# A change to a kernel

A Trainium2 kernel in raw Bass. Each change is traced through the code before it is run; then its result is given, and at the end why.

## The inputs

From the reference program:

~~~python
D_MODEL = 2048
BATCH = 1
SEQ = 256
DEPTH = 2
CHUNK = 64
N_META = 16
Q_BLOCK = 128
N_MIXERS = 2
RMS_EPS = 1e-6
DA_HEADS = 8
DA_HEAD_DIM = D_MODEL // (2 * DA_HEADS)
DA_V_DIM = 2 * DA_HEAD_DIM
ROPE_THETA = 500000.0
ROPE_DIM = DA_HEAD_DIM // 4
POOL_WINDOWS = (2, 4, 8, 16)
POOL_GROUPS = len(POOL_WINDOWS)
POOL_GROUP_DIM = D_MODEL // POOL_GROUPS
N_ATTN_LAYERS = (DEPTH + 1) // 2
N_POOL_LAYERS = DEPTH // 2
DEPTH_2 = 1
PLE_DIM = 256
NORM_EPS = 1e-6
RW_HEADS = 16
RW_HEAD_DIM = 64
RW_WIDTH = RW_HEADS * RW_HEAD_DIM
RW_DECAY_LORA = 64
RW_A_LORA = 64
RW_GATE_LORA = 160
RW_GN_EPS = 64e-5
RW_COLS = 3 * RW_WIDTH + RW_DECAY_LORA + RW_A_LORA + RW_GATE_LORA
RW_SPLITS = (RW_WIDTH, 2 * RW_WIDTH, 3 * RW_WIDTH, 3 * RW_WIDTH + RW_DECAY_LORA, 3 * RW_WIDTH + RW_DECAY_LORA + RW_A_LORA)
MLA_HEADS = 8
MLA_Q_RANK = 512
MLA_KV_RANK = 512
MLA_NOPE = 128
MLA_ROPE = 64
MLA_V = 128
MLA_COLS = MLA_Q_RANK + MLA_KV_RANK + MLA_ROPE
ROPE_BASE = 10000.0
D_FF = 5632
def setup_inputs(seed=0):
    out = dict(first_inputs(seed))
    for name, value in second_inputs(seed + 1).items():
        if name != "x":
            out[name + "_2"] = value
    return out
def setup_inputs(seed=0):
    import zlib
    import numpy as np
    out = dict(_drawn_inputs(seed))
    spreads = {}
    factors = {'pre_mix_norm_2': 2.904,
     'rw_w2_2': 8.0,
     'rw_k_k_2': 7.636,
     'rw_lnx_w_2': 35.959,
     'rw_lnx_b_2': 36.711,
     'mla_q_norm_2': 8.0,
     'mla_kv_norm_2': 8.0,
     'post_mix_norm_2': 5.35,
     'pre_ffn_norm_2': 4.68,
     'conv_b_2': 4.758,
     'post_ffn_norm_2': 22.845,
     'ple_norm_2': 30.396}
    for name, (base, spread) in spreads.items():
        noise = np.random.default_rng([zlib.crc32(name.encode()), seed]).standard_normal(out[name].shape)
        drawn = base * np.exp(spread * noise) if base else spread * noise
        out[name] = __import__('jax').numpy.asarray(drawn.astype(out[name].dtype))
    for name, factor in factors.items():
        out[name] = (out[name] * factor).astype(out[name].dtype)
    return out
~~~

## The kernel

This version passes the check below. Parts that the changes do not touch are left out, as marked.

~~~python
from contextlib import ExitStack
import math
import numpy as np
import concourse.bass as bass
from concourse import mybir
F32 = mybir.dt.float32
F32R = mybir.dt.float32r
I32 = mybir.dt.int32
ALU = mybir.AluOpType
ACT = mybir.ActivationFunctionType
AX = mybir.AxisListType
P = 128
D = 2048
META = 16
SEQ = 256
ROWS = META + SEQ
KT = D // P
# ... lines 18 to 22 left out
HEAD_V = 256
# ... lines 24 to 27 left out
RW_N = 64
# ... lines 29 to 32 left out
MLA_SCALE = 192 ** -0.5
# ... lines 34 to 43 left out
PARAMS_OF = [
    ("pre0", 16), ("pre1", 16), ("post0", 16), ("post1", 16), ("subln", 2), ("lam", 4), ("pool_scale", 16),
# ... lines 46 to 49 left out
PARAM, N_PARAMS = {}, 0
# ... lines 51 to 53 left out
CONSTS_OF = [("ident", 128), ("ones", 128), ("head_ones", 128)]
CONSTS_FIRST = [("rope_cos", ROWS), ("rope_sin", ROWS)]
CONSTS_RW = [("before", 64), ("upto", 64), ("after", 64), ("eye", 64), ("level0_t", 64)] + [
    (f"level{n}", 64) for n in range(6)] + [("head_sel", 40), ("centre", 128)]
def columns(table):
    at, n = {}, 0
    for name, count in table:
        at[name] = (n, n + count)
        n += count
    return at, n
def stage_consts():
    def fill(table, parts):
        at, n = columns(table)
# ... lines 67 to 72 left out
    base = fill(CONSTS_OF, {"ident": np.eye(P), "ones": np.ones((P, P)), "head_ones": head})
# ... lines 74 to 79 left out
    parts = {"before": i < t, "upto": i <= t, "after": i > t, "eye": i == t}
# ... lines 81 to 87 left out
def at(value, i, step):
    return value if i is None else i * step + value
class Steps:
    def __init__(self, engine, sem):
        self.engine, self.sem, self.n, self.turn, self.per = engine, sem, 0, None, 0
# ... lines 93 to 104 left out
class Chip:
    def __init__(self, nc, ctx):
# ... lines 107 to 111 left out
        self.xa = [self.sb(ctx, f"xa_{x}", [P, KT, ROWS], F32R) for x in ("hi", "lo")]
# ... lines 113 to 117 left out
        self.ps = ctx.enter_context(nc.psum_tensor("banks", [P, 8, 512], F32))
# ... lines 119 to 125 left out
    def const(self, name):
        a, b = columns(CONSTS_OF)[0][name]
        return self.consts[:, a:b]
    def param(self, name, k, rows=P):
        return self.params[0:rows, PARAM[name] + k:PARAM[name] + k + 1]
def wide(table, n):
    return table.unsqueeze(1).to_broadcast([P, n, table.shape[1]])
# ... lines 133 to 147 left out
def products(c, pe, n, x, tiles, outs, cols, first, last, i=None, step=0, ready=None, each=False, before=None, halves=(0, 1), used=True, single=None):
    w_hi, w_lo = c.w_hi[n % RAW], c.w_lo[n % RAW]
    x_hi, x_lo = x
    for half in halves:
        pe.wait_ge(c.sem("lo_done"), at(2 * n + half + 1, i, 2 * step))
        pair = tiles[2 * half:2 * half + 2]
        if single and half == 0:
            (k, tile), pair = pair[0], pair[1:]
            pe.wait_ge(c.sem("x_hi_ready"), KT * single + 1)
            for j, out in outs:
                a = slice(j * P, j * P + P)
                pe.matmul(out, w_hi[:, k, a], x_hi[:, tile, cols], start=True, stop=False)
                pe.matmul(out, w_lo[:, k, a], x_hi[:, tile, cols], start=False, stop=False)
            pe.wait_ge(c.sem("x_one"), single)
            for j, out in outs:
                pe.matmul(out, w_hi[:, k, j * P:j * P + P], x_lo[:, tile, cols], start=False, stop=False)
        if ready is not None:
            pe.wait_ge(c.sem("x_ready"), ready + half + 1)
        for j, out in outs:
            if before and j in before and half == halves[0]:
                before[j]()
            for k, tile in pair:
                a = slice(j * P, j * P + P)
                begin, end = first and k == tiles[0][0], last and k == tiles[-1][0]
                pe.matmul(out, w_hi[:, k, a], x_hi[:, tile, cols], start=begin, stop=False)
                pe.matmul(out, w_hi[:, k, a], x_lo[:, tile, cols], start=False, stop=False)
                done = pe.matmul(out, w_lo[:, k, a], x_hi[:, tile, cols], start=False, stop=end)
            if each and half and j < 3:
                done.then_inc(c.sem("tile_done"), 1)
    if used:
        done.then_inc(c.sem("slot_used"), 1)
def banks(c, half, length):
    return [(j, c.ps[:, 4 * half + j, 0:length]) for j in range(4)]
# ... lines 181 to 202 left out
def kept_products(c, pe, tiles):
    for _ in range(tiles):
# ... lines 205 to 213 left out
        pe.matmul(out, w_hi, c.xa[0][:, k, BOTH], start=k == 0, stop=False)
        pe.matmul(out, w_hi, c.xa[1][:, k, BOTH], start=False, stop=False)
        m = pe.matmul(out, w_lo, c.xa[0][:, k, BOTH], start=False, stop=k == KT - 1)
# ... lines 217 to 219 left out
def kept_take(c, dve, t, g):
# ... lines 221 to 223 left out
    dve.tensor_tensor(c.h[:, g, 0:SEQ], c.ps[:, 6 + g % 2, 0:SEQ], t["rs"][:, BOTH], ALU.mult).then_inc(c.sem("gate_kept"), 1)
def sum_squares(c, pe, acc, bank, cols, ready, value, done):
    pe.wait_ge(ready, value)
    n = cols.stop - cols.start
    for j in range(4):
        m = pe.matmul(c.ps[:, bank, 0:n], c.const("ones"), acc[:, j, cols], start=j == 0, stop=j == 3)
    m.then_inc(done, 1)
def root(c, act, bank, out, cols, ready, value, done, width=D, eps="eps", at=0):
    act.wait_ge(ready, value)
    act.activation(out[:, cols], c.ps[:, bank, at:at + cols.stop - cols.start], ACT.Sqrt,
                   bias=c.eps[eps], scale=1.0 / width).then_inc(done, 1)
def begin_dve(c, dve, st, cols, g_pre):
    def low(q):
        for k in range(2 * q, 2 * q + 2):
            dve.wait_ge(c.sem("x_hi_ready"), k + 1)
            m = dve.scalar_tensor_tensor(out=c.xa[1][:, k, cols], in0=c.h[:, k, cols], scalar=c.param(g_pre, k),
                                         in1=c.xa[0][:, k, cols].bitcast(F32), op0=ALU.mult, op1=ALU.subtract)
# ... lines 241 to 254 left out
def begin_act(c, act, cols, g_pre):
    def operand(kg):
        act.wait_ge(c.sem(f"h_in{kg}"), 16)
        for q in range(2 * kg, 2 * kg + 2):
            for k in range(2 * q, 2 * q + 2):
                act.activation(c.xa[0][:, k, cols], c.h[:, k, cols], ACT.Copy, scale=c.param(g_pre, k)).then_inc(c.sem("x_hi_ready"), 1)
# ... lines 261 to 263 left out
    act.copy(c.small[:, 4:5], c.eps["eps"])
# ... lines 265 to 282 left out
def boundary_dve(c, dve, st, t, b, norm, cols, g_pre, between, gained=None):
    dve.wait_ge(c.sem("root_done"), norm + 1)
    st.did(dve.reciprocal(t["rs"][:, cols], t["sd"][:, cols]))
    done = PAIRS * (b - 1)
    def scaled(q):
# ... lines 288 to 290 left out
        dve.tensor_tensor(yq, yq, wide(t["rs"][:, cols], 2), ALU.mult).then_inc(c.sem("y_scaled"), 1)
    def scaled_one(k):
        if gained is not None:
            dve.wait_ge(c.sem("y_gained"), gained + k + 1)
        return dve.tensor_tensor(c.y[:, k, cols], c.y[:, k, cols], t["rs"][:, cols], ALU.mult)
    def updated_one(k, done_by):
        dve.tensor_tensor(c.h[:, k, cols], c.h[:, k, cols], c.y[:, k, cols], ALU.add).then_inc(c.sem(done_by), 1)
    def low_one(k, done_by):
        dve.wait_ge(c.sem("x_hi_ready"), KT * b + k + 1)
        if g_pre is None:
            m = dve.tensor_tensor(c.xa[1][:, k, cols], c.h[:, k, cols], c.xa[0][:, k, cols].bitcast(F32), ALU.subtract)
        else:
            m = dve.scalar_tensor_tensor(out=c.xa[1][:, k, cols], in0=c.h[:, k, cols], scalar=c.param(g_pre, k),
                                         in1=c.xa[0][:, k, cols].bitcast(F32), op0=ALU.mult, op1=ALU.subtract)
# ... lines 305 to 310 left out
    def low(q):
        if g_pre is None:
            pair = slice(2 * q, 2 * q + 2)
            dve.wait_ge(c.sem("x_hi_ready"), KT * b + 2 * q + 2)
            dve.tensor_tensor(c.xa[1][:, pair, cols], c.h[:, pair, cols], c.xa[0][:, pair, cols].bitcast(F32),
# ... lines 316 to 346 left out
def boundary_act(c, act, b, cols, g_pre, between):
    for q in range(PAIRS):
        for k in range(2 * q, 2 * q + 2):
# ... lines 350 to 353 left out
            if g_pre is None:
                m = act.copy(c.xa[0][:, k, cols], c.h[:, k, cols])
            else:
                m = act.activation(c.xa[0][:, k, cols], c.h[:, k, cols], ACT.Copy, scale=c.param(g_pre, k))
# ... lines 358 to 367 left out
def h_sums_pe(c, pe, cols, squares):
    pe.wait_ge(c.sem("squares_ready"), squares)
    for bank, a, part in spare(cols):
        m = pe.matmul(c.ps[:, bank, a:a + part.stop - part.start], c.const("ones"), c.y[:, 0, part], start=True, stop=True)
    m.then_inc(c.sem("stats_done"), 1)
def pre_root_act(c, act, t, norm, cols):
    act.wait_ge(c.sem("stats_done"), norm + 1)
    for bank, a, part in spare(cols):
        m = act.activation(t["sd"][:, part], c.ps[:, bank, a:a + part.stop - part.start], ACT.Sqrt, bias=c.eps["eps"], scale=1.0 / D)
    m.then_inc(c.sem("root_done"), 1)
def pre_root_dve(c, dve, st, t, norm, cols):
    dve.wait_ge(c.sem("root_done"), norm + 1)
    st.did(dve.reciprocal(t["rs"][:, cols], t["sd"][:, cols]))
# ... lines 381 to 384 left out
def first_two_pe(c, pe, n0, x, b, cols, squares, chunks):
    keep_busy(c, pe, 8, c.consts, 1)
    for slot, m in enumerate(FIRST_TWO):
# ... lines 388 to 390 left out
        outs, part = chunks[half]
        products(c, pe, n0 + slot, x, [(k, 4 * s + k) for k in range(4)], outs, part, s == 0, s == 3,
                 ready=None if half else x_before(b) + 2 * s, single=b if m == 0 else None)
Y_SQUARED, Y_ADDED = 7, 4
def y_sums_begin_pe(c, pe, t, base, cols, bank, a):
    pe.wait_ge(c.sem("y_added"), Y_ADDED * (base // 4) + (3 if base == 12 else 4))
    for j in range(2 if base == 12 else 1):
        pe.matmul(c.ps[:, bank, a:a + cols.stop - cols.start], c.const("ones"), t["acc"][:, j, cols], start=j == 0, stop=False)
def y_sums_end_pe(c, pe, t, base, cols, bank, a):
    for j in range(4):
        pe.wait_ge(c.sem("y_squared"), Y_SQUARED * (base // 4) + 3 + j + 1)
        m = pe.matmul(c.ps[:, bank, a:a + cols.stop - cols.start], c.const("ones"), t["sq"][:, j, cols], start=False, stop=j == 3)
    m.then_inc(c.sem("stats_done"), 1)
def y_stage_pe(c, pe, t, n0, x, cols, base, wait_x=None, ready=None, second=None, chunks=range(4)):
    for chunk in chunks:
        if chunk == 1 and second:
            second()
        if chunk >= 2:
            pe.wait_ge(c.sem("y_taken"), base + chunk - 1)
        for s in range(4):
# ... lines 411 to 415 left out
            products(c, pe, n0 + 4 * chunk + s, x, [(k, 4 * s + k) for k in range(4)],
                     banks(c, chunk % 2, cols.stop - cols.start), cols, s == 0, s == 3,
                     ready=None if ready is None or chunk else ready + 2 * s, each=chunk == s == 3,
                     single=ready // PAIRS if ready is not None and chunk == s == 0 else None)
    y_sums_end_pe(c, pe, t, base, cols, 0, 0)
def gained(c, act, chunk, j, cols, g_post, src):
    k = 4 * chunk + j
    return act.activation(c.y[:, k, cols], src, ACT.Copy, scale=c.param(g_post, k))
def sqrt_table(c, act):
    act.activation(c.small[:, 5:6], c.small[:, 4:5], ACT.Sqrt)
def y_take_act(c, act, chunk, done, cols, base, t, g_post):
    n, half = cols.stop - cols.start, 4 * (chunk % 2)
    bank = lambda j: c.ps[:, half + j, 0:n]
# ... lines 429 to 463 left out
def y_stage_split(c, split, take, n0, begun=2, first=4):
    for m in range(begun, 18):
# ... lines 466 to 469 left out
        elif m == first + 1:
            take(0, n0 + first)
        elif m % 4 == 1 and m > 5:
            take((m - 5) // 4, n0 + m - 1)
BLOCKS = [(0, 0, 16, 16), (1, 0, 64, 80), (1, 64, 128, 144), (2, 0, 64, 208), (2, 64, 128, 272)]
QUERIES = [(0, 16), (16, 144), (144, 272)]
# ... lines 476 to 481 stand in the diff
    def part(kg):
        ks = slice(4 * kg, 4 * kg + 4)
        sp.dma_start(c.h[:, ks], a["h0"][:, ks]).then_inc(c.sem(f"h_in{kg}"), 16)
    slot(0)
    sp.dma_start(c.params[:], a["params"]).then_inc(c.sem("params_in"), 16)
    part(0)
    part(1)
    slot(1)
    part(2)
    part(3)
# ... lines 492 to 495 left out
def attn_pe(c, t, pe):
    ps, S = c.ps, c.sem
# ... lines 498 to 503 left out
    def out_slot(slot, s, half, js, **how):
        pe.wait_ge(S("z_lo_ready"), 2 * s + 2)
        outs = banks(c, half, ROWS)
        products(c, pe, FIRST_SLOT["attn_out"] + slot, c.xb, [(k, 4 * s + k) for k in range(4)], [outs[j] for j in js],
                 slice(0, ROWS), s == 0, False, **how)
    G_FIRST = (2, 3, 0, 1)
    def values():
        for j in range(2):
            for kb, (a, b) in enumerate(SEEN_BY):
                m = pe.matmul(ps[:, 6 + j, a:b], t["vn"][:, kb, j * P:j * P + P], t["at"][:, kb, a:b],
                              start=kb == 0, stop=kb == 2)
        m.then_inc(S("values_done"), 1)
# ... lines 516 to 531 stand in the diff
                tiles = [(k, 4 * s + k) for k in range(4)]
                if h == 0 and s == 3:
                    products(c, pe, 3, c.xa, tiles, outs, slice(0, ROWS), False, False, ready=6, halves=(0,), used=False)
                    begin_sums()
# ... lines 536 to 546 stand in the diff
            scores(h)
        if old:
            if not cur:
                w("at_ready", h - 1)
# ... lines 551 to 560 stand in the diff
        if h > HEADS:
            out_slot(3, 0, 1, (0, 1), used=False)
            w("o_ready", h - 1)
            out_slot(3, 0, 1, (2,), used=False)
        if old:
            if cur:
# ... lines 567 to 569 left out
            for j in range(tiles):
                m = pe.matmul(ps[:, 5 if cur else 7, 0:ROWS], c.const("ones"), t["osq"][:, j, :], start=j == 0, stop=j == tiles - 1)
# ... lines 572 to 576 left out
            w("oroot_done", h - 1)
            out_slot(3, 0, 1, (3,))
            out_slot(4, 1, 1, (3,))
        if cur:
            w("a_ready", h)
            if old:
# ... lines 583 to 588 stand in the diff
            pe.transpose(ps[:, 7, 0:128], a[:, 1, P:2 * P], idt)
# ... lines 590 to 597 stand in the diff
            out_slot(2, 2, 0, (2, 3), halves=(1,))
    head(0, None, True, False, False)
    head(1, None, True, True, False)
    with pe.Fori(0, HEADS - 2) as i:
        head(2, i, True, True, True)
    head(HEADS, None, False, True, True)
    head(HEADS + 1, None, False, False, True)
def attn_act(c, t, act):
    ps, S = c.ps, c.sem
    begin_act(c, act, slice(0, ROWS), "pre0")
    def head(h, i, proj, cur, old):
        n = 8 * h
        w = lambda sem, v: act.wait_ge(S(sem), at(v, i, 1))
        sp = lambda s: split_hi(c, act, n + s, i, 8)
        if proj:
            if h:
                sp(2)
# ... lines 615 to 621 stand in the diff
            sp(2)
        if cur:
            if h == 1:
                act.wait_ge(S("lam_steps"), 3)
                act.activation(t["lam"][:, 2:4], t["lam"][:, 6:8], ACT.Exp).then_inc(S("lam_steps"), 1)
            w("negmax_ready", h)
            if old:
                w("a_ready", h - 1)
            for comp in range(2):
                if comp and proj:
                    sp(6)
                for q, a, b, keys in BLOCKS:
                    s = SCORES_AT[q]
                    m = act.activation(t["p"][a:b, comp, q, 0:keys], ps[a:b, 4 + comp, s:s + keys], ACT.Exp,
                                       bias=t["st"][a:b, 6 + 3 * comp + q:7 + 3 * comp + q], scale=SCALE,
# ... lines 637 to 649 left out
        if old:
            w("osum_done", h - 1)
            act.activation(t["so"][:], ps[:, 5 if cur else 7, 0:ROWS], ACT.Sqrt, bias=c.eps["eps"],
                           scale=1.0 / HEAD_V).then_inc(S("oroot_done"), 1)
# ... lines 654 to 660 left out
        if proj:
            if not cur:
                sp(9)
            w("g_ready", h + 1)
            g = c.y[:, bass.ds(at(2 * h, i, 2), 2), :]
            act.activation(g, g, ACT.Silu).then_inc(S("gate_ready"), 1)
        if old:
            w("z_ready", h - 1)
            act.copy(c.xb[0][:, bass.ds(at(2 * h - 4, i, 2), 2), :], t["o"][:]).then_inc(S("z_hi_ready"), 1)
# ... lines 670 to 675 left out
def attn_pool(c, t, pool, st):
    S = c.sem
# ... lines 678 to 680 left out
    pool.memset(t["vt"][:], 0.0)
    pool.memset(t["st"][:, 12:18], 1.0)
    pool.memset(t["st"][:, 0:12], 0.0).then_inc(S("zeros"), 1)
def attn_dve(c, t, dve, st):
    ps, S = c.ps, c.sem
# ... lines 686 to 689 left out
    lam = c.params[:, PARAM["lam"]:PARAM["lam"] + 4].rearrange("p (a b) -> p a b", b=2)
    dve.tensor_tensor(t["lam"][:, 0:2], lam[:, :, 0], lam[:, :, 1], ALU.mult).then_inc(S("lam_steps"), 1)
# ... lines 692 to 701 left out
        q = t["qk"][0:32, j:j + 2, :]
        dve.tensor_tensor(t["osq"][0:32], q, wide32(cos, 2), ALU.mult)
        st.did(dve.stream_shuffle(t["rot"][0:32], q, swap))
        st.did(dve.tensor_tensor(t["rot"][0:32], t["rot"][0:32], wide32(sin, 2), ALU.mult))
        return dve.tensor_tensor(q, t["osq"][0:32], t["rot"][0:32], ALU.add)
    def head(h, i, proj, cur, old):
# ... lines 708 to 713 stand in the diff
                sp(3)
            sp(4)
            if h == 0:
# ... lines 717 to 723 stand in the diff
            dve.tensor_tensor(t["qk"][:], ps[:, 0:4, 0:ROWS], wide(t["rs"][:], 4), ALU.mult).then_inc(S("keys_taken"), 1)
            w("keys_taken", h + 1)
            sp(5)
        elif cur:
            sp(2)
            w("scores_done", h)
# ... lines 730 to 748 left out
        if cur:
            if h == 1:
                dve.wait_ge(S("lam_steps"), 4)
                st.did(dve.scalar_tensor_tensor(out=t["lam"][:, 4:5], in0=t["lam"][:, 2:3], scalar=LAM_INIT,
                                                in1=t["lam"][:, 3:4], op0=ALU.add, op1=ALU.subtract))
            w("probs_ready", h)
            st.did(dve.reciprocal(t["st"][:, 18:24], t["st"][:, 12:18]))
            st.did(dve.tensor_scalar(t["st"][:, 21:24], t["st"][:, 21:24], t["lam"][:, 4:5], None, ALU.mult))
# ... lines 757 to 761 left out
                                             in1=t["p"][:, 1, q, :], op0=ALU.mult, op1=ALU.subtract)
            m.then_inc(S("a_ready"), 1)
        if proj:
            sp(8)
            if old:
                dve.wait_ge(S("osq_ready"), at(2 * (h - 1) - 1, i, 2))
                dve.tensor_tensor(t["osq"][:, 0, :], t["osq"][:, 0, :], t["osq"][:, 1, :], ALU.add).then_inc(S("osq_ready"), 1)
# ... lines 769 to 782 stand in the diff
            dve.tensor_copy(t["vn"][:, 0:2, :], ps[:, 4, :].rearrange("p (b n) -> p b n", b=2)).then_inc(S("vn_ready"), 1)
        if old:
            w("oroot_done", h - 1)
            st.did(dve.reciprocal(t["ro"][:], t["so"][:]))
            w("o_ready", h - 1)
            st.did(dve.tensor_tensor(t["o"][:], t["o"][:], wide(t["ro"][:], 2), ALU.mult))
            w("gate_ready", h - 1)
            for j in range(2):
                m = dve.scalar_tensor_tensor(out=t["o"][:, j, :], in0=t["o"][:, j, :], scalar=t["gain"][:, j:j + 1],
                                             in1=c.y[:, bass.ds(at(2 * h - 4 + j, i, 2), 1), :].rearrange("p a r -> p (a r)"),
# ... lines 793 to 796 left out
            zs = bass.ds(at(2 * h - 4, i, 2), 2)
# ... lines 798 to 809 left out
def mid_pe(c, t, pe):
    S = c.sem
# ... lines 812 to 815 left out
    products(c, pe, n0 + 5, c.xb, t4(3), banks(c, 0, ROWS), R, False, True)
    products(c, pe, n0 + 6, c.xb, t4(2), banks(c, 1, ROWS), R, False, False)
    products(c, pe, n0 + 7, c.xb, t4(3), banks(c, 1, ROWS), R, False, True)
    y_stage_pe(c, pe, t, n0, c.xb, R, 0, chunks=(2, 3))
    n0 = FIRST_SLOT["pool_in"]
    first_two_pe(c, pe, n0, c.xa, 1, R, 2, [(banks(c, g, ROWS - POOL_FROM[g]), slice(POOL_FROM[g], ROWS)) for g in range(2)])
    def chunk(n, half, free, cols, i=None):
        pe.wait_ge(S("pool_in_taken"), at(free, i, 2))
        for s in range(4):
            products(c, pe, n + s, c.xa, [(k, 4 * s + k) for k in range(4)], banks(c, half, cols.stop - cols.start), cols,
# ... lines 826 to 831 left out
    for g in range(4):
        pe.wait_ge(S("pool_in_taken" if g < 2 else "pooled_done"), 7 + g if g < 2 else g - 1)
        pe.wait_ge(S("mixed_ready"), g + 1)
        products(c, pe, FIRST_SLOT["pool_group"] + g, c.xb, [(k, 4 * g + k) for k in range(4)],
                 banks(c, g % 2, SEQ), BOTH, True, True)
    n0 = FIRST_SLOT["pool_out"]
    pe.wait_ge(S("pooled_done"), 3)
    y_stage_pe(c, pe, t, n0, c.xa, BOTH, 4, lambda s: pe.wait_ge(S("pooled_ready"), s + 1))
MIXED_AT = {8: 0, 11: 1, 15: 2, 20: 3}
POOL_FROM = [ROWS - SEQ - width for width in POOL_WINDOWS]
def mid_act(c, t, act):
    S = c.sem
# ... lines 844 to 846 left out
    root(c, act, 0, t["sd"], R, S("stats_done"), 2, S("root_done"))
# ... lines 848 to 868 left out
    for g in range(4):
        split_hi(c, act, n0 + 34 + g)
        act.wait_ge(S("pooled_done"), g + 1)
        act.copy(c.xa[0][:, 4 * g:4 * g + 4, BOTH], t["tmp"][:, :, BOTH]).then_inc(S("pooled_hi"), 1)
    n0 = FIRST_SLOT["pool_out"]
    y_stage_split(c, lambda n: split_hi(c, act, n), lambda chunk, n: y_take_act(c, act, chunk, n, BOTH, 4, t, "post1"), n0)
    root(c, act, 0, t["sd"], BOTH, S("stats_done"), 4, S("root_done"))
# ... lines 876 to 878 left out
    S = c.sem
# ... lines 880 to 896 left out
def mid_dve(c, t, dve, st):
    S, ps = c.sem, c.ps
# ... lines 899 to 907 left out
    for m in range(4, 34):
# ... lines 909 to 913 left out
        if m % 4 == 1 and m > 5 or m == 6:
# ... lines 915 to 920 left out
            dve.tensor_tensor(out, ps[:, 4 * (chunk % 2):4 * (chunk % 2) + 4, 0:cols.stop - cols.start], wide(t["rs"][:, cols], 4),
# ... lines 922 to 931 left out
    for g in range(4):
# ... lines 933 to 942 left out
        dve.tensor_tensor(c.xa[1][:, 4 * g:4 * g + 4, BOTH], t["tmp"][:, :, BOTH], c.xa[0][:, 4 * g:4 * g + 4, BOTH].bitcast(F32),
# ... lines 944 to 952 left out
def angles_begin_dve(c, t, dve, st):
# ... lines 954 to 960 left out
    for part in parts:
        st.did(dve.scalar_tensor_tensor(out=x[:], in0=turns[:], scalar=-part, in1=x[:], op0=ALU.mult, op1=ALU.add))
# ... lines 963 to 969 left out
def shifted(c, dve, st, t, half, tiles, mu, mu_at, out, taken, split=None, behind=None):
    z = t["zp"]
    dve.memset(z[:, :, 0:1], 0.0)
    turn = c.turns[taken] = c.turns.get(taken, 0) + 1
    dve.tensor_tensor(z[:, 0:tiles, 1:257], c.ps[:, 4 * half:4 * half + tiles, 0:SEQ], wide(t["rs"][:, BOTH], tiles),
# ... lines 975 to 993 left out
def norm_back(c, pe, t, src, count):
    pe.wait_ge(c.sem("norm_inverted"), count)
    for j in range(4):
        for p in range(2):
            spread = c.const("ident")[0:32, 2 * j + p:2 * j + p + 1].to_broadcast([32, 64])
# ... lines 999 to 1001 left out
def rw_pe(c, t, pe):
    ps, S = c.ps, c.sem
    first_two_pe(c, pe, FIRST_SLOT["rw_down"], c.xa, 2, BOTH, 3, [(banks(c, 0, SEQ)[:3], BOTH), (banks(c, 1, SEQ), BOTH)])
    t4 = lambda s: [(k, 4 * s + k) for k in range(4)]
    ones = c.const("head_ones")
    at_, cuts = [slice(0, 64), slice(64, 128)], [slice(64 * x, 64 * x + 64) for x in range(CHUNKS)]
    def head_sums(src, bank, done):
        for j in range(4):
            m = pe.matmul(ps[:, bank + j // 2, 256 * (j % 2):256 * (j % 2) + 256], ones, src[:, j, :], start=True, stop=True)
        m.then_inc(S(done), 1)
    for b in range(2):
# ... lines 1013 to 1015 left out
        for s in range(4 if b else 0):
            products(c, pe, n + s, c.xa, t4(s), banks(c, 1, SEQ), BOTH, s == 0, s == 3)
# ... lines 1018 to 1037 left out
        for s in range(4):
            if s == 1:
                products(c, pe, n + 6, c.xa, t4(1), banks(c, 1, SEQ), BOTH, False, False, halves=(0,), used=False)
# ... lines 1041 to 1044 left out
                products(c, pe, n + 6, c.xa, t4(1), banks(c, 1, SEQ), BOTH, False, False, halves=(1,))
                continue
            products(c, pe, n + 5 + s, c.xa, t4(s), banks(c, 1, SEQ), BOTH, s == 0, s == 3)
# ... lines 1048 to 1051 left out
        for s in range(4):
            products(c, pe, n + 10 + s, c.xa, t4(s), banks(c, 1, SEQ), BOTH, s == 0, s == 3)
# ... lines 1054 to 1110 left out
        for src, base in ((t["bt"], 0), (t["kt"], 2), (t["v"], 4)):
            for j in range(4):
                for cc in range(2):
                    out = ps[:, base + j // 2, 128 * (2 * (j % 2) + cc):128 * (2 * (j % 2) + cc) + 128]
                    part = src[:, j, 128 * cc:128 * cc + 128]
                    if base == 4:
                        m = pe.matmul(out, part, mask_of(t, "centre"), start=True, stop=True)
                    else:
                        m = pe.transpose(out, part, c.const("ident"))
# ... lines 1120 to 1165 left out
def rw_act(c, t, act):
    ps, S = c.ps, c.sem
# ... lines 1168 to 1182 left out
    for b in range(2):
# ... lines 1184 to 1190 left out
        for bank, out, name in ((0, t["w"], "w0"), (2, t["a"], "a0")):
            for j in range(4):
                m = act.activation(out[:, j, :], ps[:, bank + j // 2, 256 * (j % 2):256 * (j % 2) + 256], ACT.Sigmoid,
                                   bias=c.param(name, 4 * b + j))
# ... lines 1195 to 1198 left out
        for j in range(4):
            act.activation(t["bon"][:, j, :], t["k"][:, j, :], ACT.Square, scale=c.param("k_k", 4 * b + j))
        for j in range(4):
            m = act.activation(t["kk"][:, j, :], t["k"][:, j, :], ACT.Copy, scale=c.param("k_k", 4 * b + j))
# ... lines 1203 to 1205 left out
        act.activation(t["bon"][0:32, 0, :], ps[0:32, 2, 0:SEQ], ACT.Sqrt).then_inc(S("kk_rooted"), 1)
# ... lines 1207 to 1209 left out
        act.activation(t["w"][:], t["w"][:], ACT.Exp, scale=-DECAY)
        act.activation(t["cs"][:], t["tt4"], ACT.Exp, scale=-DECAY).then_inc(S("act_step"), 1)
        act.wait_ge(S("act_step"), b + 2)
        act.activation(t["tt4"], t["tt4"], ACT.Exp, scale=DECAY).then_inc(S("exps_ready"), 1)
# ... lines 1214 to 1251 left out
def rw_root(c, t, act, b):
    act.wait_ge(c.sem("vars_done"), b + 1)
    act.activation(t["sq"][0:32, 0, :], c.ps[0:32, 2, 0:SEQ], ACT.Sqrt, bias=c.eps["rw"][0:32],
                   scale=1.0 / RW_N).then_inc(c.sem("vars_rooted"), 1)
def rw_pool(c, t, pool, st, a):
    S = c.sem
    pool.wait_ge(S("stats_done"), 5)
# ... lines 1259 to 1266 left out
    for b in range(2):
# ... lines 1268 to 1282 left out
        for level in range(1, 6):
# ... lines 1284 to 1286 left out
            pool.tensor_tensor(t["lm"][:], t["ll"][:], wide(mask, 16), ALU.mult).then_inc(S("masked_ready"), 1)
def rw_dve(c, t, dve, st):
    ps, S = c.ps, c.sem
    n = FIRST_SLOT["rw_down"]
    masks, _ = columns(CONSTS_RW)
    mask = lambda name, k=16: wide(t["masks"][:, masks[name][0]:masks[name][1]], k)
# ... lines 1293 to 1297 left out
    dve.wait_ge(S("root_done"), 5)
    st.did(dve.reciprocal(t["rs"][:, BOTH], t["sd"][:, BOTH]))
# ... lines 1300 to 1315 left out
    for b in range(2):
# ... lines 1317 to 1376 left out
        dve.tensor_tensor(t["la"][:], gram(2, 0), mask("before"), ALU.mult)
# ... lines 1378 to 1380 left out
        for level in range(1, 6):
# ... lines 1382 to 1392 left out
            elif level < 4:
# ... lines 1394 to 1456 left out
def mla_pe(c, t, rw, pe):
    ps, S = c.ps, c.sem
    n = FIRST_SLOT["mla_in"]
    low_bank = lambda x: ps[:, 4 - 4 * x, SEQ:2 * SEQ]
    def low_sums(x):
        pe.wait_ge(S("low_squared"), x + 2)
        tiles = 4 if x else 1
        for j in range(tiles):
            m = pe.matmul(low_bank(x), c.const("ones"), t["sq4"][:, j, :], start=j == 0, stop=j == tiles - 1)
        m.then_inc(S("low_summed"), 1)
    for x in range(2):
# ... lines 1468 to 1471 left out
        for s in range(4):
            products(c, pe, n + 4 * x + s, c.xa, [(k, 4 * s + k) for k in range(4)], banks(c, 1 - x, SEQ), BOTH, s == 0, s == 3)
# ... lines 1474 to 1481 left out
    for x in range(7):
        if x == 0:
            pe.wait_ge(S("low_rooted"), 1)
        elif x == 1:
# ... lines 1486 to 1490 left out
        outs = banks(c, (x + 1) % 2, SEQ)
        products(c, pe, n + x, c.xb, [(k, (8 if x < 3 else 12) + k) for k in range(4)], outs[1:] + outs[:1], BOTH, True, True,
                 before={0: lambda: pe.wait_ge(S("low_rooted"), 2)} if x == 1 else None)
    def v_turned(x):
        pe.wait_ge(S("up_taken"), x + 1)
        for j in range(4):
            for kb in range(2):
                m = pe.transpose(ps[:, V_BANK[x] + kb, P * j:P * j + P], t["vt4"][:, j, P * kb:P * kb + P], c.const("ident"))
        m.then_inc(S("v_turned"), 1)
    def scores(h):
        e, bank = h % 2, h % 2
# ... lines 1502 to 1507 left out
    def turned(h):
        bank = 2 + h % 2
        pe.wait_ge(S("mla_probs"), h + 1)
        pe.transpose(ps[:, bank, 0:P], t["pm"][:, h % 2, 0, 0:P], c.const("ident"))
        pe.transpose(ps[:, bank, P:2 * P], t["pm"][:, h % 2, 1, 0:P], c.const("ident"))
        pe.transpose(ps[:, bank, 2 * P:3 * P], t["pm"][:, h % 2, 1, P:2 * P], c.const("ident")).then_inc(S("mla_turned"), 1)
# ... lines 1514 to 1537 left out
def mla_act(c, t, rw, act):
    ps, S = c.ps, c.sem
    n = FIRST_SLOT["mla_in"]
    def low_root(x):
        act.wait_ge(S("low_summed"), x + 1)
        act.activation(t["low_rs"][:, x, :], ps[:, 4 - 4 * x, SEQ:2 * SEQ], ACT.Sqrt, bias=c.eps["eps"], scale=1.0 / 512).then_inc(S("low_rooted"), 1)
    for m in range(2, 10):
# ... lines 1545 to 1550 left out
        if m in (5, 9):
# ... lines 1552 to 1556 left out
            for j in range(4):
                m_ = act.activation(c.xb[0][:, 8 + 4 * x + j, BOTH], t["low"][:, 4 * x + j, :], ACT.Copy,
                                    scale=c.param(("q_norm", "kv_norm")[x], j))
# ... lines 1560 to 1582 left out
    def exps(h):
# ... lines 1584 to 1586 left out
        for i, (b, a, z, keys) in enumerate(MLA_BLOCKS):
            m = act.activation(t["pm"][a:z, h % 2, b, 0:keys], ps[a:z, h % 2, SEQ * b:SEQ * b + keys], ACT.Exp,
                               bias=t["ms"][a:z, h % 2, 2 + b:3 + b], scale=MLA_SCALE, accum_out=t["ms"][a:z, h % 2, 4 + b:5 + b])
# ... lines 1590 to 1612 left out
def mla_dve(c, t, rw, dve, st):
    ps, S = c.ps, c.sem
# ... lines 1615 to 1624 left out
    for m in range(5, 10):
        if m in (5, 9):
# ... lines 1627 to 1630 left out
            dve.tensor_tensor(t["low"][:, 4 * x:4 * x + 4, :], ps[:, 4 * (1 - x):4 * (1 - x) + 4, 0:SEQ], wide(t["rs"][:, BOTH], 4),
# ... lines 1632 to 1647 left out
    for x in range(7):
# ... lines 1649 to 1654 left out
        dve.tensor_tensor(outs[x], ps[:, half:half + 4, 0:SEQ], wide(t["low_rs"][:, x // 3 if x < 6 else 1, :], 4),
# ... lines 1656 to 1665 left out
        if x == 3:
            dve.tensor_tensor(t["vt4"][:], t["vt4"][:], wide(t["sin2"][:], 4), ALU.mult)
            st.did(dve.tensor_tensor(t["qp"][:], t["qp"][:], wide(t["cos2"][:], 4), ALU.mult))
# ... lines 1669 to 1711 left out
def mix_pe(c, t, pe):
    S = c.sem
    n = FIRST_SLOT["mix"]
    t4 = lambda s: [(k, 4 * s + k) for k in range(4)]
    def chunk(number, n, x, tiles):
        if number >= 2:
            pe.wait_ge(S("mix_taken"), number - 1)
        for s, ks in enumerate(tiles):
            products(c, pe, n + s, x, ks, banks(c, number % 2, SEQ), BOTH, s == 0, s == len(tiles) - 1)
# ... lines 1721 to 1727 left out
    for k in range(2, 4):
        first = n + 8 + 12 * (k - 2)
        for x in range(2):
            chunk(4 * k - 4 + x, first + 4 * x, c.xa, [t4(s) for s in range(4)])
# ... lines 1732 to 1735 left out
    y_stage_pe(c, pe, t, n, c.xa, BOTH, 8, lambda s: pe.wait_ge(S("mix_ready"), s + 1))
MIX_TAKES = {5: 0, 9: 1, 11: 2, 13: 3}
def mix_act(c, t, act):
    S = c.sem
    n = FIRST_SLOT["mix"]
    def operand(kg):
        ks = slice(4 * kg, 4 * kg + 4)
        act.wait_ge(S("mixed"), kg + 1)
        act.copy(c.xa[0][:, ks, BOTH], c.y[:, ks, 0:SEQ]).then_inc(S("mix_hi"), 1)
# ... lines 1745 to 1769 left out
    root(c, act, 0, t["sd"], BOTH, S("stats_done"), 6, S("root_done"))
    split_hi(c, act, n + 18)
    boundary_act(c, act, 3, BOTH, "pre_ffn", {1: lambda: split_hi(c, act, FIRST_SLOT["ffn"] + 3)})
def mix_dve(c, t, dve, st):
    S, ps = c.sem, c.ps
    n = FIRST_SLOT["mix"]
    def operand(kg):
        ks = slice(4 * kg, 4 * kg + 4)
        dve.wait_ge(S("mix_hi"), kg + 1)
        dve.tensor_tensor(c.xa[1][:, ks, BOTH], c.y[:, ks, 0:SEQ], c.xa[0][:, ks, BOTH].bitcast(F32),
# ... lines 1780 to 1796 left out
    for k in range(2, 4):
        first = n + 8 + 12 * (k - 2)
        gates = [t["gates"][x][:] for x in range(2)]
        for m in range(2, 14):
# ... lines 1801 to 1803 left out
            if m in MIX_TAKES:
                x = MIX_TAKES[m]
                number = 4 * k - 4 + x
                if x < 2:
                    dve.wait_ge(S("slot_used"), first + m - 1)
                    dve.tensor_tensor(gates[x], ps[:, 4 * (x % 2):4 * (x % 2) + 4, 0:SEQ], wide(t["rs"][:, BOTH], 4),
# ... lines 1810 to 1819 left out
def ffn_pe(c, t, pe):
    S = c.sem
    n = FIRST_SLOT["ffn"]
    t4 = lambda s: [(k, 4 * s + k) for k in range(4)]
    first_two_pe(c, pe, n, c.xa, 3, BOTH, 4, [(banks(c, half, SEQ), BOTH) for half in range(2)])
    def down(n, x, operand, cols, i=None, each=False):
        products(c, pe, n + x, operand, [(k, k) for k in range(4)], banks(c, x % 2, SEQ), cols, True, True, i, 12, each=each)
    with pe.Fori(0, FF_STEPS - 1) as i:
        for x in range(2):
# ... lines 1829 to 1834 left out
            for s in range(4):
                products(c, pe, n + 8 + 4 * x + s, c.xa, t4(s), banks(c, x, SEQ), BOTH, s == 0, s == 3, i, 12)
# ... lines 1837 to 1843 left out
    def ple(half):
# ... lines 1845 to 1847 left out
        for chunk in range(2):
            if half == 0:
                pe.wait_ge(S("down_taken"), 4 * (FF_STEPS - 1) + 1 + chunk)
            elif chunk:
# ... lines 1852 to 1864 left out
    for x in range(4):
        pe.wait_ge(S("e_taken" if x < 2 else "y_taken"), x + 1 if x < 2 else 12 + x - 1)
        down(n, x, c.xa, BOTH, each=x == 3)
# ... lines 1868 to 1871 left out
    def gate(slot, chunk, s, which=None):
        n = FIRST_SLOT["ple_gate"] + slot
        w_hi, w_lo = c.w_hi[n % RAW], c.w_lo[n % RAW]
        x_hi = lambda k, tile: c.xa[0][:, 4 * s + k, META + P * tile:META + P * tile + P]
        x_lo = lambda k, tile: c.xa[1][:, 4 * s + k, META + P * tile:META + P * tile + P]
# ... lines 1877 to 1879 left out
        def tile_products(part, ks):
            out, tile, cols = part
# ... lines 1882 to 1889 left out
        for half in range(2):
# ... lines 1891 to 1903 left out
            for part in parts:
                m = tile_products(part, ks)
# ... lines 1906 to 1910 left out
    pe.wait_ge(S("root_done"), 8)
# ... lines 1912 to 1916 left out
    def turned(tile):
        for x in range(4):
            pe.wait_ge(S("ple_gated"), (1, 2, 2, 3, 3, 4, 5, 6)[4 * tile + x])
            for k in range(4):
                out = c.ps[:, H_BANK[4 * tile + x], P * k:P * k + P]
                turn = c.h[:, 4 * x + k, META + P * tile:META + P * tile + P]
                if (tile, x) in BY_DIAGONAL:
                    m = pe.matmul(out, turn, c.const("ident"), start=k == 0, stop=False)
# ... lines 1925 to 1958 left out
    at = {"sum": 34, "root": 36, "rs": 38}[what] + tile
# ... lines 1960 to 1963 left out
def ffn_act(c, t, act):
    S = c.sem
    n = FIRST_SLOT["ffn"]
    def scaled(x, f, i):
# ... lines 1968 to 1970 left out
        for j in range(4):
            tile = 44 * x + 4 * f + j
            m = act.activation(t["conv"][x][:, j, :], t["up"][x][:, j, 2:], ACT.Identity,
                               bias=conv_param(c, 3, tile, i), scale=conv_param(c, 2, tile, i))
# ... lines 1975 to 2005 left out
    act.copy(c.xa[0][:, 0:4, BOTH], t["ff"][:]).then_inc(S("ff_hi"), 1)
# ... lines 2007 to 2062 left out
    def rooted(tile):
        act.wait_ge(S("squares_ready"), 5 + tile)
        act.activation(row_norm(c, "root", tile), row_norm(c, "sum", tile), ACT.Sqrt, bias=c.eps["eps"],
                       scale=1.0 / D).then_inc(S("root_done"), 1)
# ... lines 2067 to 2093 left out
def ffn_pool(c, t, pool, st, a):
    S = c.sem
    pool.wait_ge(S("stats_done"), 7)
# ... lines 2097 to 2104 left out
def ffn_dve(c, t, dve, st):
    S, ps = c.sem, c.ps
    n = FIRST_SLOT["ffn"]
    out = lambda x: ps[:, 4 * (x % 2):4 * (x % 2) + 4, 0:SEQ]
    def taken(x, f, i, done):
        dve.wait_ge(S("slot_used"), done)
        dve.tensor_tensor(t["up"][x][:, :, 2:], out(x), wide(t["rs"][:, BOTH], 4), ALU.mult).then_inc(S("up_out_taken"), 1)
# ... lines 2112 to 2174 left out
    dve.tensor_tensor(c.xa[1][:, 0:4, BOTH], t["ff"][:], c.xa[0][:, 0:4, BOTH].bitcast(F32), ALU.subtract).then_inc(S("ff_ready"), 1)
# ... lines 2176 to 2202 left out
    def squared_last():
        part = y[:, 1, last_part(1)]
# ... lines 2205 to 2209 left out
    def reciprocal(tile):
        dve.wait_ge(S("root_done"), 9 + tile)
        st.did(dve.reciprocal(row_norm(c, "rs", tile), row_norm(c, "root", tile)))
    def row_out(tile, x):
        dve.wait_ge(S("turned"), HEADS + 4 * tile + x + 1)
        dve.scalar_tensor_tensor(out=y[:, tile, of_chunk(x)], in0=e[:, tile, of_chunk(x)], scalar=row_norm(c, "rs", tile),
                                 in1=ps[:, H_BANK[4 * tile + x], :], op0=ALU.mult, op1=ALU.add).then_inc(S("h_ready"), 1)
# ... lines 2217 to 2247 left out
    dve.tensor_scalar(diagonal(t), c.const("ident"), row_norm(c, "rs", 1), None, ALU.mult).then_inc(S("squares_ready"), 1)
# ... lines 2249 to 2259 left out
def program(nc, a):
    with ExitStack() as ctx:
        c = Chip(nc, ctx)
        c.turns, c.kept = {}, 0
        c.eps = {"eps": c.small[:, 0:1], "rw": c.small[:, 1:2]}
# ... lines 2265 to 2292 left out
        with ExitStack() as second:
# ... lines 2294 to 2318 left out
            late = place(second, [(f"late_{n}", [P, 4, ROWS]) for n in ("acc", "sq", "tmp")])
            late = {n: late[f"late_{n}"] for n in ("acc", "sq", "tmp")}
# ... lines 2321 to 2344 left out
        S = c.sem
# ... lines 2346 to 2401 left out
        for part in parts:
# ... lines 2403 to 2459 left out
    for half, part in enumerate(e.transpose(2, 1, 0, 3, 4).reshape(2, P, 4, SLOT_N)):
# ... lines 2461 to 2511 left out
~~~

## The check

Each version is built for the chip and then run in the instruction-level simulator with its race detector on. The run must end, and the outputs must be finite and agree with the reference within bounds. A version can fail by a data race, a semaphore race, a deadlock, NaN or inf, wrong values, a read of memory that it has not written, or a refusal by the build. The simulator fills memory that was never written with NaN and refuses most reads of bytes that still belong to an earlier tile.

## Change 1, to the kernel above

~~~diff
--- before.py
+++ after.py
@@ -476,6 +476,7 @@
 SCORES_AT = [0, 16, 160]
 SEEN_BY = [(0, 272), (80, 272), (208, 272)]
 SCALE = 128 ** -0.5
+HALF_ROWS = ROWS // 2
 def begin_load(c, t, sp, a):
     def slot(n):
         sp.dma_start(c.raw[n][:], a["weights"][n]).then_inc(c.raw_full[n], 16)
@@ -516,16 +517,23 @@
     def begin_sums():
         pe.wait_ge(S("consts_in"), 32)
         pe.wait_ge(S("squares_ready"), 1)
-        for j in range(2):
-            m = pe.matmul(ps[:, 7, 0:ROWS], c.const("ones"), c.y[:, j, :], start=j == 0, stop=j == 1)
+        pe.wait_ge(S("lam_steps"), 1)
+        pe.matmul(ps[:, 7, ROWS + HALF_ROWS:ROWS + HALF_ROWS + 2], c.const("ones"), t["lam"][:, 0:2], start=True,
+                  stop=True).then_inc(S("lam_steps"), 1)
+        for part in range(2):
+            for j in range(2):
+                m = pe.matmul(ps[:, 6 + part, ROWS:ROWS + HALF_ROWS], c.const("ones"), c.y[:, j, HALF_ROWS * part:HALF_ROWS * (part + 1)],
+                              start=j == 0, stop=j == 1)
         m.then_inc(S("stats_done"), 1)
-        pe.wait_ge(S("lam_steps"), 1)
-        pe.matmul(ps[:, 4, 0:2], c.const("ones"), t["lam"][:, 0:2], start=True, stop=True).then_inc(S("lam_steps"), 1)
     def head(h, i, proj, cur, old):
         s0 = 8 * h
         w = lambda sem, v: pe.wait_ge(S(sem), at(v, i, 1))
-        if h:
-            free = {2: lambda: w("g_ready", h), 0: lambda: w("values_out_taken", h)}
+        free = {2: lambda: w("g_ready", h), 0: lambda: w("values_out_taken", h)} if h > 1 else None
+        second = banks(c, 1 if h == 0 else 0, ROWS)
+        if h == 1:
+            second = [(j, ps[:, 4 + j, 0:ROWS]) for j in (2, 3)] + second[0:2]
+        late = {0: {2: lambda: pe.wait_ge(S("root_done"), 1), 3: lambda: pe.wait_ge(S("lam_steps"), 3)},
+                1: {0: lambda: pe.wait_ge(S("keys_taken"), 2)}}.get(h)
         if proj:
             for s in range(4):
                 outs = [banks(c, 0, ROWS)[j] for j in G_FIRST]
@@ -536,11 +544,13 @@
                     products(c, pe, 3, c.xa, tiles, outs, slice(0, ROWS), False, True, ready=6, halves=(1,))
                     continue
                 products(c, pe, s0 + s, c.xa, tiles, outs,
-                         slice(0, ROWS), s == 0, s == 3, i, 8, ready=None if h else 2 * s, before=free if h and s == 0 else None)
+                         slice(0, ROWS), s == 0, s == 3, i, 8, ready=None if h else 2 * s, before=free if s == 0 else None)
         if h == HEADS:
             out_slot(0, 0, 0, G_FIRST, before=free)
         if cur:
             w("qk_ready", h)
+            if h == 1:
+                pe.wait_ge(S("values_out_taken"), 1)
             if old:
                 w("at_ready", h - 1)
                 w("vn_ready", h - 1)
@@ -551,10 +561,13 @@
                 w("vn_ready", h - 1)
             values()
         if proj:
-            w("keys_taken", h + 1)
+            if h == 1:
+                pe.wait_ge(S("g_ready"), 1)
+            elif h:
+                w("keys_taken", h + 1)
             for s in range(4):
-                products(c, pe, s0 + 4 + s, c.xa, [(k, 4 * s + k) for k in range(4)], banks(c, 0, ROWS),
-                         slice(0, ROWS), s == 0, s == 3, i, 8)
+                products(c, pe, s0 + 4 + s, c.xa, [(k, 4 * s + k) for k in range(4)], second, slice(0, ROWS), s == 0, s == 3, i, 8,
+                         before=late if s == 0 else None)
         if h == HEADS:
             out_slot(1, 1, 0, range(4))
             out_slot(2, 2, 0, range(4), halves=(0,), used=False)
@@ -583,6 +596,11 @@
                 w("o_ready", h - 1)
             idt = c.const("ident")
             a = t["a"].rearrange("p (t k) -> p t k", t=3)
+            for j in range(2):
+                pe.transpose(ps[:, 4, j * P:j * P + P], t["vt"][:, j, 0:P], idt)
+                pe.transpose(ps[:, 4, 256 + j * P:384 + j * P], t["vt"][:, j, P:2 * P], idt)
+            if h == 1:
+                pe.wait_ge(S("g_ready"), 2)
             pe.transpose(ps[:, 6, 16:144], a[:, 1, 0:P], idt)
             pe.transpose(ps[:, 6, 0:16], a[0:16, 0, 0:P], idt[0:16, 0:16])
             pe.transpose(ps[:, 6, 144:272], a[:, 2, 0:P], idt)
@@ -590,8 +608,6 @@
             pe.transpose(ps[:, 7, 128:256], a[:, 2, P:2 * P], idt)
             pe.transpose(ps[:, 6, 272:400], a[:, 2, 2 * P:3 * P], idt)
             for j in range(2):
-                pe.transpose(ps[:, 4, j * P:j * P + P], t["vt"][:, j, 0:P], idt)
-                pe.transpose(ps[:, 4, 256 + j * P:384 + j * P], t["vt"][:, j, P:2 * P], idt)
                 m = pe.transpose(ps[:, 7, 256 + j * P:384 + j * P], t["vt"][:, j, 2 * P:3 * P], idt)
             m.then_inc(S("turned"), 1)
         if h == HEADS:
@@ -615,7 +631,9 @@
                 sp(3)
             sp(4)
         if h == 0:
-            root(c, act, 7, t["sd"], slice(0, ROWS), S("stats_done"), 1, S("root_done"))
+            act.wait_ge(S("stats_done"), 1)
+            act.activation(t["sd"].rearrange("p (a r) -> p a r", a=2), ps[:, 6:8, ROWS:ROWS + HALF_ROWS], ACT.Sqrt, bias=c.eps["eps"],
+                           scale=1.0 / D).then_inc(S("root_done"), 1)
         if proj:
             sp(5)
         if h == HEADS:
@@ -708,6 +726,7 @@
         n = 8 * h
         w = lambda sem, v: dve.wait_ge(S(sem), at(v, i, 1))
         sp = lambda s: split_lo(c, dve, n + s, i, 8)
+        g_at, v_at = 6 if h < 2 else 2, 0 if h else 4
         if proj:
             if h:
                 sp(2)
@@ -717,7 +736,7 @@
                 dve.wait_ge(S("root_done"), 1)
                 st.did(dve.reciprocal(t["rs"][:], t["sd"][:]))
                 dve.wait_ge(S("lam_steps"), 2)
-                dve.tensor_copy(t["lam"][:, 6:8], ps[:, 4, 0:2]).then_inc(S("lam_steps"), 1)
+                dve.tensor_copy(t["lam"][:, 6:8], ps[:, 7, ROWS + HALF_ROWS:ROWS + HALF_ROWS + 2]).then_inc(S("lam_steps"), 1)
             dve.wait_ge(S("slot_used"), at(n + 4, i, 8))
             if cur:
                 w("scores_done", h)
@@ -769,14 +788,14 @@
             dve.wait_ge(S("slot_used"), at(n + 8, i, 8))
             if h == 0:
                 dve.wait_ge(S("zeros"), 1)
-            dve.tensor_tensor(c.y[:, bass.ds(at(2 * h, i, 2), 2), :], ps[:, 2:4, 0:ROWS], wide(t["rs"][:], 2),
+            dve.tensor_tensor(c.y[:, bass.ds(at(2 * h, i, 2), 2), :], ps[:, g_at:g_at + 2, 0:ROWS], wide(t["rs"][:], 2),
                               ALU.mult).then_inc(S("g_ready"), 1)
         if h == HEADS:
             sp(3)
         if cur:
             w("turned", h)
         if proj:
-            dve.tensor_tensor(t["vt"][:, :, 0:ROWS], ps[:, 0:2, 0:ROWS], wide(t["rs"][:], 2),
+            dve.tensor_tensor(t["vt"][:, :, 0:ROWS], ps[:, v_at:v_at + 2, 0:ROWS], wide(t["rs"][:], 2),
                               ALU.mult).then_inc(S("values_out_taken"), 1)
             sp(9)
         if cur:
~~~

### Trace

1. The hunks in order.
 - Constant `HALF_ROWS` = 272 // 2 = 136.
 - `begin_sums`: the lam product moves from bank 4, columns 0:2, to bank 7, columns 408:410, and goes first. The square sums split into bank 6 and bank 7, columns 272:408. Semaphores `lam_steps`, `stats_done`.
 - PE `head`: `free` exists only for h > 1. `second` gives banks 4..7 at h = 0, banks 6, 7, 0, 1 at h = 1, banks 0..3 later. `late` holds waits on `root_done`, `lam_steps`, `keys_taken`.
 - PE `head`, cur part: a wait `values_out_taken` 1 at h = 1 before the scores.
 - PE second projection: no `keys_taken` wait at h = 0, `g_ready` 1 at h = 1.
 - PE transposes: the bank 4 ones move first, and `g_ready` 2 is awaited at h = 1 before bank 6.
 - ACT: the root reads `ps[:, 6:8, 272:408]`.
 - DVE: `g_at`, `v_at`, and the lam copy from bank 7.

2. Shapes. `t["sd"]` split with a=2 is [P, 2, 136], and `ps[:, 6:8, 272:408]` is [P, 2, 136]. Part 0 sums `c.y` columns 0:136 in bank 6, part 1 sums 136:272 in bank 7, so sd column 136a + r gets its own sum. Column 410 is below 512. Each matmul stays in one bank. The Trainium skill (Advanced Engine Details) says one instruction may read several PSUM banks. The ScalarE read is legal.

3. Does a `start=True` damage a neighbour in bank 7? The PSUM page of the Trainium skill says it clears the written-bits of the whole bank, not the data. The lam product is one complete matmul issued before part 1, and part 1 runs j = 0 then j = 1 with nothing between in bank 7. Bank 6's group is likewise unbroken. The lam values stay as data until read, so this is sound.

4. `lam_steps`. DVE's product gives 1, before `head(0)`. PE waits 1 and its matmul gives 2. DVE waits 2 and its copy gives 3. ACT at h = 1 waits 3 and gives 4. The new PE wait for 3 only the DVE copy can satisfy first. Can the earlier wait for 1 block? DVE's increment precedes `head(0)` and rests on nothing from `begin_sums`. It closes.

5. h = 0, readers of banks 6 and 7. ACT reads both after `stats_done` 1, which sits on the last sum matmul. DVE copies lam only after `dve.wait_ge(c.sem("root_done"), 1)`-style waiting, so ACT and DVE do not meet in bank 7. PE meanwhile finishes slot 3 in banks 0..3.

6. h = 0, second projection, slots 4..7. `before` is called when `half == halves[0]`, per j, ahead of the first matmul: j = 0, 1 write banks 4, 5, which nothing reads; j = 2 waits `root_done` 1, then writes bank 6; j = 3 waits `lam_steps` 3, then writes bank 7. DVE may read lam in bank 7 while PE is in bank 6: separate banks. Deadlock? DVE issues `sp(4)` before its `root_done` wait, and ACT has `sp(4)` before the root, so slot 4's split does not stand behind slot 4's products.

7. The removed `keys_taken` 1 wait: what now keeps slot 8 of h = 1, with `free` None, from writing banks 0..3 while DVE takes q and k of h = 0? `products` waits `lo_done` 2·8 + 1 = 17. DVE reaches that only through its splits, and in order it runs the take, then `w("keys_taken", h + 1)`, then `sp(5)`. That wait is for completion of the take, and `sp(5)` and `sp(8)` follow it. Even slot 5 (`lo_done` 11) stands behind it. The read is ordered.

8. DVE takes at h = 0. `g_at` = 6, `v_at` = 4. The slot's j = 0, 1 were v (old banks 0, 1) and j = 2, 3 were g (old 2, 3). `banks(c, 1, ROWS)` puts them in 4, 5 and 6, 7: matching. Both come after `slot_used` 8.

9. h = 1, scores. They write banks 4 and 5, where v of h = 0 was. The new wait `values_out_taken` 1 precedes `scores(h)`. DVE produces it at the end of head 0 from finished slots 4..7, so it arrives. It also covers the `t["vt"]` bytes that PE transposes later, replacing what `free` gave.

10. h = 1, second projection, slots 12..15. The order is j = 2, 3, 0, 1. `g_ready` 1 precedes bank 6 and 7, whose last h = 0 reader is that g take. j = 0 waits `keys_taken` 2 before bank 0; bank 1 comes after. DVE's take needs `slot_used` 12 and `scores_done` 1, both issued earlier by PE; its `sp(4)` for slot 12 comes before that take. No cycle. DVE reads g at 6:8 (h < 2) and v at 0:2: matching.

11. h = 1, transposes. Bank 6 and 7 hold g of h = 1 until `g_ready` 2, which is awaited before the first bank 6 or 7 transpose. The new wait may make a cycle: DVE needs `sp(8)` before `g_ready` 2, and `sp(8)` needs ACT's high split. Could ACT place that split behind `turned` 1? Those ACT lines are left out. However, for h = 2 to 7 DVE does `sp(8)` before its second `osq_ready` addition, that feeds the `osum` matmul, and PE issues that matmul before the transposes that give `turned`. ACT's split 8 must therefore precede any `turned` wait in the passing loop body. `head(1)` goes through the same function, so only an unseen special case could differ. The PE slots 12..15 it needs are issued already.

12. Bank 4 transposes moved first. They still follow `a_ready` h, hence `probs_ready` h, so ACT's exps have left bank 4. The DVE `vn` copy of bank 4 from the previous head was awaited by `vn_ready` h - 1 before the scores; at h = 1 there is none. The `t["vt"]` source is awaited through `values_out_taken` h in `free` for h ≥ 2 and step 9 for h = 1. DVE overwrites `vt` only after `turned`, which sits on the last transpose.

13. h = 2, first trip. Slot 16 starts at j = 2: `free` waits `g_ready` 2, then j = 0 waits `values_out_taken` 2. Banks 2 and 3 were last read by the q and k take of h = 1, which PE awaited with `keys_taken` 2 in step 10. Banks 0 and 1 held v of h = 1, covered by `values_out_taken` 2, which DVE gives after `turned` 1, already issued. `second` is banks 0..3 again, `late` is None, `g_at` = 2, `v_at` = 0, `keys_taken` 3 is awaited. A middle trip, h = 5, is the old code with the transposes reordered.

14. h = 8 and 9. `free` exists at 8 for `out_slot(0, ...)` with waits `g_ready` 8 and `values_out_taken` 8. Bank 4 first at h = 8 closes as in step 12. At h = 9 nothing changed is used.

15. Weighing. Every new PSUM placement has a matching read index and a wait between last reader and next writer. The riskiest access is slot 8 writing banks 0..3 without a wait of its own, closed by `w("keys_taken", h + 1)` ahead of `sp(5)` on DVE. The second risk, the `g_ready` 2 wait, is closed by the loop's own dependency in step 11. The forecast is a pass.

Verdict before the run: it passes the check (chance of passing: 87 in 100).

### Result

The version passed the check. It also gave the right result on a Trainium2 chip.

## Why change 1 passed

A near version failed with a data race:

~~~text
PsumBankConflict: PSUM bank conflict (core 0): Activation READ(banks) and the earlier PE WRITE(banks) both use PSUM bank 7, partitions 0-31, and nothing orders them: the earlier instruction is PE instruction #173 and engine Activation is only synchronized with PE instructions through #172.
Prior Instruction I-411 :  PE Matmult wait:S[lam_steps]>=1 out=[dt.float32@banks_set+3992:[[4096, 128], [1, 2]]] in=[dt.float32@lam_sb_set:[[8, 128], [1, 2]], dt.float32@consts_sb_set+128:[[384, 128], [1, 128]]] start_tensor_calc=True stop_tensor_calc=True tile_size=(128, 128) tile_position=(0, 0)  update:S[lam_steps]++1
[cut]
~~~

From that version to this one:

~~~diff
--- before.py
+++ after.py
@@ -518,4 +518,7 @@
         pe.wait_ge(S("consts_in"), 32)
         pe.wait_ge(S("squares_ready"), 1)
+        pe.wait_ge(S("lam_steps"), 1)
+        pe.matmul(ps[:, 7, ROWS + HALF_ROWS:ROWS + HALF_ROWS + 2], c.const("ones"), t["lam"][:, 0:2], start=True,
+                  stop=True).then_inc(S("lam_steps"), 1)
         for part in range(2):
             for j in range(2):
@@ -523,6 +526,4 @@
                               start=j == 0, stop=j == 1)
         m.then_inc(S("stats_done"), 1)
-        pe.wait_ge(S("lam_steps"), 1)
-        pe.matmul(ps[:, 7, ROWS + HALF_ROWS:ROWS + HALF_ROWS + 2], c.const("ones"), t["lam"][:, 0:2], start=True, stop=True).then_inc(S("lam_steps"), 1)
     def head(h, i, proj, cur, old):
         s0 = 8 * h
~~~

The easiest break was bank 7 at head 0. PE writes the lam product to columns 408:410 there, while ACT's root reads columns 272:408 of banks 6 and 7. Disjoint columns do not help: the PSUM page of the Trainium skill says two engines may not use one bank in the same quadrant at once.

What orders them is program order on PE. The lam `pe.matmul` now stands before the square sums, and `m.then_inc(S("stats_done"), 1)` sits on the last sum. The TensorE page says matmuls complete in program order, so ACT's `act.wait_ge(S("stats_done"), 1)` covers the lam write too.

In the near version the same matmul followed that increment. Its message names the write at `banks_set+3992` (7 · 512 + 408) as PE instruction #173, with Activation synchronized only through #172, likely the last sum matmul. The Activation read is likely the head 0 root. The near version was not run on a chip.

The other readers are closed as well. DVE copies lam after `root_done` 1, and PE reuses bank 7 only after `root_done` 1 and `lam_steps` 3. The later `start=True` clears written-bits, not data, and the lam product is a finished single matmul that needs those bits no more.

The trace in hindsight. The forecast was right. Steps 3 and 5 decide it together: lam is issued before part 1, and ACT waits for the last sum. Neither names the ACT read against the lam write as the danger, nor the completion order on PE that closes it; step 15 ranks slot 8 and the `g_ready` 2 wait instead. Step 11 rests on left-out ACT lines and partly on left-out PE lines around the `osq` sums. The pass settles its doubt about a deadlock at `g_ready` 2 for this program.

To carry over. When a matmul result is moved into a PSUM bank that another engine reads afterwards in the same quadrant, check that what the reader waits for covers that matmul, as an increment by that matmul or a later one on PE does, even if the columns are disjoint.
